# Gated linear-recurrence block, stick-breaking attention, output projection and final norm

A Trainium2 kernel in raw Bass, and a series of changes to it. Each change is traced through the code, then its result is given.

The kernel runs four phases: a gated recurrent block, its output projection, stick-breaking attention over 8 head pairs, and a last projection with a final norm. Weights stream as units through a four-slot ring, `stage`. The sync engine loads a slot, ACT writes `w_hi`, the vector engine writes the remainder `w_lo`, and PE multiplies the hi and lo parts in three matmuls. The counts `stage_full`, `hi_ready`, `lo_ready` and `w_used` order these steps, and in step q of a phase's loop ACT and the vector engine split unit q + 12. In attention, ACT takes sigmoids of the scores in PSUM, the vector engine scans them into suffix products, PE transposes the weights and applies the values, and Pool makes the masks and several lo parts.

## The inputs

The reference program's inputs, by name, type and shape:

~~~text
x: float32 [1, 512, 2048]
a_norm: float32 [1, 2048]
a_w_in: float32 [1, 2048, 5120]
a_conv_w: float32 [1, 4, 2560]
a_conv_b: float32 [1, 2560]
a_w_r: float32 [1, 10, 256, 256]
a_b_r: float32 [1, 2560]
a_w_i: float32 [1, 10, 256, 256]
a_b_i: float32 [1, 2560]
a_lambda: float32 [1, 2560]
a_w_out: float32 [1, 2560, 2048]
kv_norm: float32 [2048]
w_kv: float32 [2048, 4096]
b_norm: float32 [1, 2048]
b_w_in: float32 [1, 2048, 4096]
b_w_out: float32 [1, 2048, 2048]
final_norm: float32 [2048]
~~~

## The kernel

This version passes the check below. Parts that the changes do not touch are left out, as marked.

~~~python
from contextlib import ExitStack
import concourse.bass as bass
from concourse import mybir
F32 = mybir.dt.float32
F32R = mybir.dt.float32r
ACT = mybir.ActivationFunctionType
ALU = mybir.AluOpType
AX = mybir.AxisListType
P = 128
S = 512
D = 2048
R = 2560
KD = D // P
KR = R // P
TT = S // P
HEADS = 16
PAIRS = HEADS // 2
BLOCKS = 10
TAPS = 4
EPS = 1e-6
LRU_C = 8.0
SCALE = float(P) ** -0.5
MASKED = -1e30
RING = 4
AHEAD = 12
LOOK = AHEAD - RING
TURN = 10
N1, N2, N3, N4 = 36, 20, 32, 64
B1, B2, B3 = BLOCKS // 2, KD // 4, PAIRS
U1 = 0
U2 = U1 + N1 * B1
U3 = U2 + N2 * B2
U4 = U3 + N3 * B3
UEND = U4 + N4
C_CONV, C_CB, C_BR, C_BI, C_LAM, C_GA, C_GKV, C_GB = 0, 80, 100, 120, 140, 160, 176, 192
NC = 208
NORM_ROWS, A_ROWS, B_ROWS = (C_GA, 48), (0, 120), (C_BI, 40)
X_CHUNKS = (0, 2, 4, 8, 12, 16)
FULL_GROUPS, U_HALF, U_LAST = 3, 48, 56
Z_AT = {3: (4, 0), 2: (5, 0), 0: (5, 384), 1: (6, 0)}
WT_AT = {0: (4, 0), 1: (5, 0), 3: (5, 384), 2: (6, 0)}
W_OFF = {0: 0, 1: 128, 2: 384, 3: 768}
K_OFF = {0: 0, 1: 129, 2: 386, 3: 771}
WT_OFF = {0: 0, 1: 512, 3: 896, 2: 1024}
BANK_COLS = ((4, 0, 512), (5, 512, 512), (6, 1024, 256))
I_ORDER = (3, 2, 0, 1)
LOG1P_TERMS = (1 / 17, 1 / 15, 1 / 13, 1 / 11, 1 / 9, 1 / 7, 1 / 5, 1 / 3)
def build(nc, x, a_norm, a_w_in, a_conv_w, a_conv_b, a_w_r, a_b_r, a_w_i, a_b_i, a_lambda, a_w_out,
          kv_norm, w_kv, b_norm, b_w_in, b_w_out, final_norm, out):
    with ExitStack() as ctx:
        def sb(name, shape, dt=F32, scope=ctx):
            return scope.enter_context(nc.sbuf_tensor(name, shape, dt))
        def sem(name):
            return ctx.enter_context(nc.semaphore(name))
# ... lines 55 to 88 left out
            with ExitStack() as mem2:
                x1 = sb("x1", [P, 2, S], F32, mem2)
                sq = sb("sq", [P, 2, S], F32, mem2)
                acc = sb("acc", [P, S], F32, mem2)
        with ExitStack() as mem34:
            o_hi = sb("o_hi", [P, HEADS, S], F32R, mem34)
            o_lo = sb("o_lo", [P, HEADS, S], F32R, mem34)
            x1_f = sb("x1_f", [P, 4, S], F32, mem34)
            with ExitStack() as mem3:
                ident_r = sb("ident_r", [P, P], F32R, mem3)
                mask_r = sb("mask_r", [P, P], F32R, mem3)
                mask_f = sb("mask_f", [P, P], F32, mem3)
                q_hi = sb("q_hi", [P, 2, S], F32R, mem3)
                q_lo = sb("q_lo", [P, 2, S], F32R, mem3)
                k_hi = sb("k_hi", [P, 2, S], F32R, mem3)
                k_lo = sb("k_lo", [P, 2, S], F32R, mem3)
                v_hi = sb("v_hi", [P, TT, 2 * P], F32R, mem3)
                v_lo = sb("v_lo", [P, TT, 2 * P], F32R, mem3)
                sg = sb("sg", [P, 2, S], F32, mem3)
                kf = sb("kf", [P, 2, S], F32, mem3)
                keep = sb("keep", [P, 1284], F32, mem3)
# ... lines 110 to 118 left out
        ps = [ctx.enter_context(nc.psum_tensor(f"ps{b}", [P, S], F32)) for b in range(8)]
# ... lines 120 to 169 left out
        sg_ready = sem("sg_ready")
        qk_f = sem("qk_f")
        qk_hi_ready = sem("qk_hi_ready")
        qk_lo_ready = sem("qk_lo_ready")
        v_hi_ready = sem("v_hi_ready")
        v_lo_ready = sem("v_lo_ready")
        z_ready = sem("z_ready")
        sig_ready = sem("sig_ready")
        stick_ready = sem("stick_ready")
        wgt_ready = sem("wgt_ready")
        wt_turned = sem("wt_turned")
        wt_hi_ready = sem("wt_hi_ready")
        wt_lo_ready = sem("wt_lo_ready")
        pv_done = sem("pv_done")
        o_f = sem("o_f")
        o_hi_ready = sem("o_hi_ready")
        o_lo_ready = sem("o_lo_ready")
        x1_f_ready = sem("x1_f_ready")
        x1_f_used = sem("x1_f_used")
# ... lines 189 to 195 left out
        def f(ap):
            return ap.bitcast(F32)
        def gain_column(phase, j):
            if phase == 1:
                return C_GA + 2 * (j % 18 % 8) if j % 18 < 16 else None
            if phase == 3:
                return (C_GB if j // 8 < 2 else C_GKV) + 2 * (j % 8)
            return None
        def ahead(phase, n, last, q):
            u = q + AHEAD
            if u < n or not last:
                return phase, u % n, u
            return phase + 1, u - n, u
        block = ctx.enter_context(nc.Block())
        @block.sync
        def _(sp):
            def load(src, j, first, u):
                if not first:
                    sp.wait_ge(lo_ready, u - RING + 1)
                dst = stage[:, j % RING, :]
                if src.shape[0] == 2 * P:
                    dst = dst.rearrange("p (k c) -> p k c", k=2)
                    src = src.rearrange("(k p) c -> p k c", p=P)
                sp.dma_start(dst, src).then_inc(stage_full[j % RING], 16)
            def at(col, width=256):
                return bass.ds(col if isinstance(col, int) else sp.snap(col), width)
            def src1(n, j):
                j = j % 18
                if j >= 16:
                    w = a_w_r if j == 16 else a_w_i
                    return w[0, at(n, 1), :, :].rearrange("a r c -> (a r) c")
                return a_w_in[0, 256 * (j % 8):256 * (j % 8) + 256, at(n * 256 + (j // 8) * R)]
            def src3(p, j):
                w, half = ((b_w_in[0], 1), (b_w_in[0], 0), (w_kv, 0), (w_kv, 1))[j // 8]
                w = w.rearrange("r (n c) -> n r c", c=256)
                return w[at(p + half * PAIRS, 1), 256 * (j % 8):256 * (j % 8) + 256, :].rearrange("n r c -> (n r) c")
            def rows_of(dst, first, src, signal):
                sp.dma_start(dst[first:first + src.shape[0], :], src).then_inc(signal, 16)
            def load_x(c):
                a, b = P * X_CHUNKS[c], P * X_CHUNKS[c + 1]
                sp.dma_start(xraw[:, :, a:b], x_v[:, :, a:b]).then_inc(x_in[c], 16)
            def by_tile(v):
                return v.rearrange("a (t p) -> (a t) p", p=P)
            x_v = x.rearrange("b (t p) n -> p (b t) n", p=P)
            rows_of(rows_n, 0, by_tile(a_norm), norm_rows_in)
            load_x(0)
            rows_of(rows_n, 16, kv_norm.rearrange("(t p) -> t p", p=P), norm_rows_in)
            rows_of(rows_n, 32, by_tile(b_norm), norm_rows_in)
            load(src1(0, 0), 0, True, 0)
            for c in range(1, 4):
                load_x(c)
                load(src1(0, c), c, True, c)
            load_x(4)
            for dst, first, src in ((rows_a, 0, a_conv_w.rearrange("a k (t p) -> (a k t) p", p=P)),
                                    (rows_a, 80, by_tile(a_conv_b)), (rows_a, 100, by_tile(a_b_r)),
                                    (rows_b, 0, by_tile(a_b_i)), (rows_b, 20, by_tile(a_lambda))):
                rows_of(dst, first, src, rows_in)
            for j in range(RING, N1):
# ... lines 254 to 285 left out
        def _(pe):
            def product(dst, a_hi, a_lo, b_hi, b_lo, start, stop, check=True):
                for n, (a, b) in enumerate(((a_hi, b_hi), (a_hi, b_lo), (a_lo, b_hi))):
                    mm = pe.matmul(dst, a, b, start=start and n == 0, stop=stop and n == 2,
                                   skip_group_check=not check)
                return mm
            def unit_t(j, u, bank, m_hi, m_lo, k0, k_end):
                pe.wait_ge(lo_ready, u + 1)
                s = j % RING
                for kk in range(2):
                    for m in range(2):
                        c = 256 * kk + P * m
                        mm = product(ps[bank + m][:, :], w_hi[:, s, c:c + P], w_lo[:, s, c:c + P],
                                     m_hi[:, k0 + kk, :], m_lo[:, k0 + kk, :],
                                     k0 + kk == 0, k0 + kk == k_end - 1)
                mm.then_inc(w_used, 1)
            def turn_rows(rows, piece):
                c, n = piece
                return pe.transpose(ps[3][:, c:c + n], rows[0:n, :], ident[0:n, 0:n])
            def turn_x(k0):
                if k0 in X_CHUNKS:
                    pe.wait_ge(x_in[X_CHUNKS.index(k0)], 16)
                for k in (k0, k0 + 1):
                    if k >= 4:
                        pe.wait_ge(x_lo_ready, k - 3)
                    for t in range(TT):
                        mm = pe.transpose(ps[4 + k % 4][:, P * t:P * t + P], xraw[:, t, P * k:P * k + P],
                                          ident[:, :])
                    mm.then_inc(x_turned, 1)
            def spread(nth):
                pe.wait_ge(diag_ready, nth)
                pe.matmul(ps[4][:, :], ones[:, :], diag[:, :, :].rearrange("p t n -> p (t n)"),
                          start=True, stop=True).then_inc(rs_spread, 1)
            def unit1(it, j):
                u = it * N1 + (U1 + j)
                b, jj = j // 18, j % 18
                if jj < 16:
                    unit_t(j, u, 2 * (jj // 8), x_hi, x_lo, 2 * (jj % 8), KD)
                else:
                    if jj == 16:
                        pe.wait_ge(xc_lo_ready, it * 4 + (2 * b + 2))
                    unit_t(j, u, 4 + 2 * (jj - 16), xc_hi, xc_lo, 0, 2)
# ... lines 328 to 331 left out
            for j in range(8):
                if j < 7:
                    turn_x(2 * j + 2)
                if j == 3:
                    pe.wait_ge(table_ready, 1)
                    pe.wait_ge(rows_in, 16 * 5)
                    turn_rows(rows_a, A_ROWS)
# ... lines 339 to 355 left out
            def proj3(j, u):
                if j < 24:
                    unit_t(j, u, 2 * (j // 8 % 2), x_hi, x_lo, 2 * (j % 8), KD)
                    return
                pe.wait_ge(lo_ready, u + 1)
                s = j % RING
                for kk in range(2):
                    k = 2 * (j % 8) + kk
                    for t in range(TT):
                        mm = product(ps[2 + t // 2][:, 256 * (t % 2):256 * (t % 2) + 256],
                                     x_hi[:, k, P * t:P * t + P], x_lo[:, k, P * t:P * t + P],
                                     w_hi[:, s, 256 * kk:256 * kk + 256], w_lo[:, s, 256 * kk:256 * kk + 256],
                                     k == 0 and t % 2 == 0, k == KD - 1, check=False)
                mm.then_inc(w_used, 1)
            def scores(p, h):
                pe.wait_ge(qk_lo_ready, p * 4 + 4)
                if h == 1:
                    pe.wait_ge(wt_lo_ready, p * 6 + 3)
                for i in I_ORDER:
                    bank, c = Z_AT[i]
                    n = P * (i + 1)
                    product(ps[bank][:, c:c + n], q_hi[:, h, P * i:P * i + P], q_lo[:, h, P * i:P * i + P],
                            k_hi[:, h, 0:n], k_lo[:, h, 0:n], True, False, check=False)
                    mm = pe.matmul(ps[bank][:, c + n - P:c + n], ident_r[:, :], mask_r[:, :],
                                   start=False, stop=True, skip_group_check=True)
                    if i != 2:
                        mm.then_inc(z_ready, 1)
            def turn_weights(p, h):
                pe.wait_ge(wgt_ready, p * 8 + (4 * h + 4))
                for k in (0, 1, 3, 2):
                    bank, c = WT_AT[k]
                    for i in range(k, TT):
                        mm = pe.transpose(ps[bank][:, c + P * (i - k):c + P * (i - k) + P],
                                          wgt[:, W_OFF[i] + P * k:W_OFF[i] + P * k + P], ident[:, :])
                    if k != 1:
                        mm.then_inc(wt_turned, 1)
            def values(p, h):
                pe.wait_ge(wt_lo_ready, p * 6 + (3 * h + 3))
                pe.wait_ge(v_lo_ready, p * 4 + 4)
                if h == 1:
                    pe.wait_ge(o_f, p * 2 + 1)
                for k in range(TT):
                    a, n = WT_OFF[k], S - P * k
                    mm = product(ps[7][:, P * k:S], v_hi[:, k, P * h:P * h + P], v_lo[:, k, P * h:P * h + P],
                                 wt_hi[:, a:a + n], wt_lo[:, a:a + n], k == 0, k == TT - 1, check=False)
                mm.then_inc(pv_done, 1)
            for j in range(TURN):
                if j < 8:
                    pe.wait_ge(x1_lo_ready, 2 * j + 2)
                if j == 6:
                    pe.wait_ge(acc_step, 2 + KD)
                    for t in range(TT):
                        mm = pe.matmul(ps[5][:, t:t + 1], acc[:, P * t:P * t + P], ones[:, 0:1],
                                       start=True, stop=True)
                    mm.then_inc(stat_ready, 1)
                proj3(j, U3 + j)
            spread(2)
            pe.wait_ge(mask_made, 4)
            def pair_rest(p, next_unit):
                for j in range(TURN, N3 + TURN):
                    if j == 26:
                        scores(p, 0)
                    if j == 30:
                        turn_weights(p, 0)
                    if j == 32:
                        scores(p, 1)
                    if j == 34:
                        values(p, 0)
                    if j == 36:
                        turn_weights(p, 1)
                    if j == 38:
                        values(p, 1)
                    if j < 32:
                        proj3(j, p * N3 + (U3 + j))
                    else:
                        next_unit(j - 32)
            with pe.Fori(0, B3 - 1) as it:
                pair_rest(it, lambda j: proj3(j, it * N3 + (U3 + N3 + j)))
            def add_x1(bank, t, k0, n):
                for m in range(n):
                    mm = pe.matmul(bank[:, P * m:P * m + P], x1_f[:, (k0 + m) % 4, P * t:P * t + P], ident[:, :],
                                   is_transpose=True, start=m == 0, stop=False, skip_group_check=True)
                return mm
            def unit4(j):
# ... lines 440 to 445 left out
                if k == 0:
# ... lines 447 to 451 left out
                    if n == 4:
                        mm.then_inc(x1_f_used, 1)
                pe.wait_ge(lo_ready, U4 + j + 1)
                s, w = j % RING, 512 // heads
                for kk in range(heads):
                    for t in range(TT):
                        mm = product(ps[4 * (c % 2) + t][:, 0:w], o_hi[:, k + kk, P * t:P * t + P],
                                     o_lo[:, k + kk, P * t:P * t + P], w_hi[:, s, w * kk:w * kk + w],
                                     w_lo[:, s, w * kk:w * kk + w], False, k + kk == KD - 1, check=False)
                mm.then_inc(w_used, 1)
            def last_columns():
                pe.wait_ge(x1_f_ready, KD)
                for t in range(TT):
                    add_x1(ps[t], t, KD - 2, 2)
                    for j in range(8):
                        if t == 0:
                            pe.wait_ge(lo_ready, U4 + U_LAST + j + 1)
                        hi_w, lo_w = (last_hi, last_lo) if j < 4 else (w_hi, w_lo)
                        for kk in range(2):
                            k, c = 2 * j + kk, 256 * kk
                            mm = product(ps[t][:, 0:256], o_hi[:, k, P * t:P * t + P], o_lo[:, k, P * t:P * t + P],
                                         hi_w[:, j % 4, c:c + 256], lo_w[:, j % 4, c:c + 256],
                                         False, k == KD - 1, check=False)
                    mm.then_inc(tile_done, 1)
            pair_rest(B3 - 1, unit4)
            for j in range(TURN, U_LAST):
# ... lines 478 to 480 left out
        def _(act):
            def split_hi(phase, j, slot):
                col = gain_column(phase, j)
                if col is None:
                    nc.scalar.activation(w_hi[:, slot, :], stage[:, slot, :], ACT.Copy).then_inc(hi_ready, 1)
                    return
                nc.scalar.activation(w_hi[:, slot, 0:256], stage[:, slot, 0:256], ACT.Identity,
                                     scale=cT[:, col:col + 1])
                nc.scalar.activation(w_hi[:, slot, 256:512], stage[:, slot, 256:512], ACT.Identity,
                                     scale=cT[:, col + 1:col + 2]).then_inc(hi_ready, 1)
            def hi(phase, j, u):
                act.wait_ge(stage_full[u % RING], 16 * (u // RING + 1))
                if u >= RING:
                    act.wait_ge(w_used, u - RING + 1)
                split_hi(phase, j, u % RING)
            def hi_at(phase, n, base, it, last, q):
                ph, j, off = ahead(phase, n, last, q)
                slot = off % RING
                first = base + off - slot
                act.wait_ge(stage_full[slot], it * (4 * n) + (4 * first + 16))
                act.wait_ge(w_used, it * n + (base + off - RING + 1))
                split_hi(ph, j, slot)
            def x_parts(a, b):
                for k in range(a, b):
                    act.wait_ge(x_turned, k + 1)
                    nc.scalar.copy(x_hi[:, k, :], ps[4 + k % 4][:, :]).then_inc(x_hi_ready, 1)
            act.wait_ge(table_ready, 1)
            for j in range(8):
                x_parts(2 * j, 2 * j + 2)
                hi(1, j, U1 + j)
                if j == 4:
                    act.wait_ge(lam_exp, 1)
                    nc.scalar.activation(lam[:, 1, :], lam[:, 0, :], ACT.Exp, scale=-1.0).then_inc(lam_exp, 1)
                if j >= 1:
                    c = (j - 1) // 2
                    for t in (0, 1) if j % 2 else (2, 3):
                        xs = xraw[:, t, 512 * c:512 * c + 512]
                        nc.scalar.activation(xs, xs, ACT.Square, accum_out=ss5[:, t, c:c + 1]).then_inc(ss_ready, 1)
            hi(1, 8, U1 + 8)
            act.wait_ge(sqrt_in, 1)
            nc.scalar.activation(small[:, 1, :], small[:, 1, :], ACT.Sqrt).then_inc(sqrt_out, 1)
            for j in range(9, AHEAD):
                hi(1, j, U1 + j)
            def work1(it, pos):
                b = 1 if pos >= 26 else 0
                rel = pos - 18 * b
                if rel == 11:
                    for m in range(2):
# ... lines 529 to 534 left out
                if pos in range(18, 26) or pos in range(36, 44):
# ... lines 536 to 538 left out
                    if rel == 0:
                        act.wait_ge(w_used, it * N1 + (U1 + 18 * b + 18))
                        for m in range(2):
                            act.wait_ge(gate_ready, it * 4 + (2 * b + m + 1))
# ... lines 543 to 547 left out
                    if rel == 1:
# ... lines 549 to 555 left out
                        for m in range(2):
                            act.wait_ge(a_ready, it * 4 + (2 * b + m + 1))
                            nc.scalar.activation(rbuf[:, m, :], abuf[:, m, :], ACT.Square).then_inc(a2_ready, 1)
                    if rel == 3:
                        for m in range(2):
# ... lines 561 to 567 left out
            def body1(it, last):
                for q in range(N1):
                    hi_at(1, N1, U1, it, last, q)
                    work1(it, q + LOOK)
# ... lines 572 to 574 left out
            def work2(it, pos):
                for b in range(2):
                    if pos == 10 * b + 11:
                        for m in range(2):
                            act.wait_ge(res_step, it * 8 + (4 * b + m + 3))
                            act.wait_ge(acc_step, it * 4 + (2 * b + m + 1))
                            nc.scalar.activation(sq[:, m, :], x1[:, m, :], ACT.Square).then_inc(sq_ready, 1)
                            nc.scalar.copy(x_hi[:, bass.ds(it * 4 + (2 * b + m), 1), :],
                                           x1[:, m:m + 1, :]).then_inc(x1_hi_ready, 1)
            def body2(it, last):
                for q in range(N2):
                    hi_at(2, N2, U2, it, last, q)
                    work2(it, q + LOOK)
                    if last and q + LOOK == 26:
                        act.wait_ge(sqrt_in, 2)
                        nc.scalar.activation(small[:, 1, :], small[:, 1, :], ACT.Sqrt).then_inc(sqrt_out, 1)
# ... lines 591 to 593 left out
            def sticks(p, h, tiles):
                for i in tiles:
                    bank, c = Z_AT[i]
                    n = P * (i + 1)
                    act.wait_ge(z_ready, p * 6 + (3 * h + bank - 3))
                    nc.scalar.activation(keep[:, K_OFF[i]:K_OFF[i] + n], ps[bank][:, c:c + n], ACT.Sigmoid,
                                         scale=-SCALE).then_inc(sig_ready, 1)
                    nc.scalar.activation(wgt[:, W_OFF[i]:W_OFF[i] + n], ps[bank][:, c:c + n], ACT.Sigmoid,
                                         scale=SCALE).then_inc(sig_ready, 1)
            def turned_hi(p, h):
                for n, (bank, a, w) in enumerate(BANK_COLS):
                    act.wait_ge(wt_turned, p * 6 + (3 * h + n + 1))
                    nc.scalar.copy(wt_hi[:, a:a + w], ps[bank][:, 0:w]).then_inc(wt_hi_ready, 1)
            def out_hi(p, h):
                act.wait_ge(o_f, p * 2 + (h + 1))
                nc.scalar.copy(o_hi[:, bass.ds(p * 2 + h, 1), :], kf[:, h:h + 1, :]).then_inc(o_hi_ready, 1)
            def work3(p, pos):
# ... lines 611 to 615 left out
                for at, (dst, c) in ((15, (q_hi, 0)), (23, (k_hi, 2))):
                    if pos == at:
                        for m in range(2):
                            act.wait_ge(qk_f, p * 4 + (c + m + 1))
                            nc.scalar.copy(dst[:, m, :], kf[:, m, :]).then_inc(qk_hi_ready, 1)
                if pos == 31:
                    act.wait_ge(w_used, p * N3 + (U3 + N3))
                    for t in range(TT):
                        nc.scalar.activation(v_hi[:, t, :], ps[2 + t // 2][:, 256 * (t % 2):256 * (t % 2) + 256],
                                             ACT.Identity, scale=rs_tok[:, t:t + 1]).then_inc(v_hi_ready, 1)
                if pos in (25, 31):
                    sticks(p, pos // 31, (3, 2))
# ... lines 628 to 633 left out
            def body3(p, last):
                for q in range(N3):
                    if q + LOOK == 23:
                        work3(p, q + LOOK)
                    hi_at(3, N3, U3, p, last, q)
                    if q + LOOK != 23:
                        work3(p, q + LOOK)
            with act.Fori(0, B3 - 1) as it:
                body3(it, False)
            body3(B3 - 1, True)
            def square(bank, w, t, c, nth):
                act.wait_ge(x2_taken, nth)
                nc.scalar.activation(bank[:, 0:w], bank[:, 0:w], ACT.Square,
                                     accum_out=ss5[:, t, c:c + 1]).then_inc(x2_sq, 1)
            def squares(c):
                for t in range(TT):
                    square(ps[4 * (c % 2) + t], 512 if c < FULL_GROUPS else 256, t, c, TT * c + t + 1)
            for u in range(AHEAD, N4):
# ... lines 652 to 654 left out
                    split_hi(4, u, u % RING)
                elif u < U_LAST + 4:
                    nc.scalar.activation(last_hi[:, u % RING, :], stage[:, u % RING, :], ACT.Copy).then_inc(hi_ready, 1)
                else:
                    act.wait_ge(w_used, U4 + u - 8 + 1)
                    split_hi(4, u, u % RING)
                if u in (20, 36, 52):
                    squares((u - 20) // 16)
            squares(FULL_GROUPS)
            for t in range(TT):
                square(ps[t], 256, t, 4, 4 * TT + t + 1)
                act.wait_ge(sqrt_in, 3 + t)
                nc.scalar.activation(small[:, 1, t:t + 1], small[:, 1, t:t + 1], ACT.Sqrt).then_inc(sqrt_out, 1)
                act.wait_ge(rs_ready, 3 + t)
                nc.scalar.activation(x2[:, t, 0:D // 2], x2[:, t, 0:D // 2], ACT.Identity,
                                     scale=rs_tok[:, t:t + 1]).then_inc(scaled_a, 1)
        @block.vector
        def _(dve):
            own = [0]
            def link(ins):
                own[0] += 1
                ins.then_inc(dve_small, 1)
                dve.wait_ge(dve_small, own[0])
            def lo(phase, j, slot, u):
                dve.wait_ge(hi_ready, u + 1)
                col = gain_column(phase, j)
                if col is None:
                    nc.vector.tensor_tensor(w_lo[:, slot, :], stage[:, slot, :], f(w_hi[:, slot, :]),
                                            ALU.subtract).then_inc(lo_ready, 1)
                    return
                nc.vector.scalar_tensor_tensor(w_lo[:, slot, 0:256], stage[:, slot, 0:256], cT[:, col:col + 1],
                                               f(w_hi[:, slot, 0:256]), ALU.mult, ALU.subtract)
                nc.vector.scalar_tensor_tensor(w_lo[:, slot, 256:512], stage[:, slot, 256:512],
                                               cT[:, col + 1:col + 2], f(w_hi[:, slot, 256:512]),
                                               ALU.mult, ALU.subtract).then_inc(lo_ready, 1)
            def lo_at(phase, n, base, it, last, q):
                ph, j, off = ahead(phase, n, last, q)
                lo(ph, j, off % RING, it * n + (base + off))
            def rsqrt(total, mean, root, tmp, dst, nth):
                link(nc.vector.tensor_scalar(mean, total, 1.0 / D, EPS, ALU.mult, ALU.add))
                nc.vector.reciprocal(root, mean).then_inc(sqrt_in, 1)
                dve.wait_ge(sqrt_out, nth)
                link(nc.vector.tensor_tensor(tmp, root, root, ALU.mult))
                link(nc.vector.tensor_tensor(tmp, tmp, mean, ALU.mult))
                link(nc.vector.tensor_scalar(tmp, tmp, -0.5, 1.5, ALU.mult, ALU.add))
                nc.vector.tensor_tensor(dst, root, tmp, ALU.mult).then_inc(rs_ready, 1)
                dve.wait_ge(rs_ready, nth)
            def diagonals():
                for t in range(TT):
                    ins = nc.vector.tensor_scalar(diag[:, t, :], ident[:, :], rs_tok[:, t:t + 1], None, ALU.mult)
                ins.then_inc(diag_ready, 1)
            def take_rb(nth):
                dve.wait_ge(rs_spread, nth)
                nc.vector.tensor_copy(rb[:, :], ps[4][:, :]).then_inc(rb_ready, 1)
                dve.wait_ge(rb_ready, nth)
            def x_parts(a, b):
                for k in range(a, b):
                    dve.wait_ge(x_hi_ready, k + 1)
                    nc.vector.tensor_tensor(x_lo[:, k, :], ps[4 + k % 4][:, :], f(x_hi[:, k, :]),
                                            ALU.subtract).then_inc(x_lo_ready, 1)
            def table(piece, nth):
                c, n = piece
                dve.wait_ge(rows_turned, nth)
                return nc.vector.tensor_copy(cT[:, c:c + n], ps[3][:, c:c + n])
            table(NORM_ROWS, 1).then_inc(table_ready, 1)
            absl, e, s, s2, po, mx = (lam[:, n, :] for n in range(6))
            for j in range(8):
                x_parts(2 * j, 2 * j + 2)
                if j == 0:
                    dve.wait_ge(table_ready, 1)
                lo(1, j, j % RING, U1 + j)
                if j == 3:
                    table((0, C_GA), 2).then_inc(table_ready, 1)
                    dve.wait_ge(table_ready, 2)
                    lm = cT[:, C_LAM:C_LAM + KR]
                    link(nc.vector.tensor_scalar(mx, lm, -1.0, 0.0, ALU.mult, ALU.max))
                    nc.vector.scalar_tensor_tensor(absl, mx, 2.0, lm, ALU.mult, ALU.add).then_inc(lam_exp, 1)
            lo(1, 8, 8 % RING, U1 + 8)
            dve.wait_ge(x_turned, KD)
            for t in (2, 3):
# ... lines 735 to 754 left out
            def work1(it, pos):
                for b in range(2):
                    rel = pos - 18 * b
                    t0 = it * 4 + 2 * b
                    if rel == 8:
                        dve.wait_ge(w_used, it * N1 + (U1 + 18 * b + 8))
                        for m in range(2):
                            nc.vector.tensor_tensor(ib[:, m, :], ps[m][:, :], rb[:, :],
# ... lines 763 to 812 left out
            def body1(it, last):
                for q in range(N1):
                    lo_at(1, N1, U1, it, last, q)
                    work1(it, q + LOOK)
# ... lines 817 to 843 left out
            def body2(it, last):
                for q in range(N2):
                    lo_at(2, N2, U2, it, last, q)
                    work2(it, q + LOOK)
                    if last and q + LOOK == 26:
                        dve.wait_ge(stat_ready, 1)
                        rsqrt(ps[5][:, 0:TT], small[:, 0, :], small[:, 1, :], small[:, 2, :], rs_tok[:, :], 2)
                        diagonals()
            with dve.Fori(0, B2 - 1) as it:
                body2(it, False)
            body2(B2 - 1, True)
            take_rb(2)
            def sticks(p, h, tiles):
                for i in tiles:
                    n, idx = P * (i + 1), I_ORDER.index(i)
                    a, w = K_OFF[i], W_OFF[i]
                    dve.wait_ge(sig_ready, p * 16 + (8 * h + 2 * idx + 2))
                    back = keep[:, a + n - 1::-1] if a == 0 else keep[:, a + n - 1:a - 1:-1]
                    nc.vector.tensor_tensor_scan(back, back, back, 1.0, ALU.mult, ALU.bypass).then_inc(stick_ready, 1)
                for i in tiles:
                    n, idx = P * (i + 1), I_ORDER.index(i)
                    a, w = K_OFF[i], W_OFF[i]
                    dve.wait_ge(stick_ready, p * 8 + (4 * h + idx + 1))
                    nc.vector.tensor_tensor(wgt[:, w:w + n], wgt[:, w:w + n], keep[:, a + 1:a + 1 + n],
                                            ALU.mult).then_inc(wgt_ready, 1)
            def turned_lo(p, h):
                for n, (bank, a, w) in enumerate(BANK_COLS):
                    dve.wait_ge(wt_hi_ready, p * 6 + (3 * h + n + 1))
                    nc.vector.tensor_tensor(wt_lo[:, a:a + w], ps[bank][:, 0:w], f(wt_hi[:, a:a + w]),
                                            ALU.subtract).then_inc(wt_lo_ready, 1)
            def out_f(p, h):
                dve.wait_ge(pv_done, p * 2 + (h + 1))
                dve.wait_ge(qk_lo_ready, p * 4 + 4)
                nc.vector.tensor_tensor(kf[:, h, :], ps[7][:, :], sg[:, h, :], ALU.mult).then_inc(o_f, 1)
# ... lines 878 to 911 left out
            def body3(p, last):
                for q in range(N3):
                    if q + LOOK == 23:
                        work3(p, q + LOOK)
                    lo_at(3, N3, U3, p, last, q)
                    if q + LOOK != 23:
                        work3(p, q + LOOK)
            with dve.Fori(0, B3 - 1) as it:
                body3(it, False)
            body3(B3 - 1, True)
            def take(bank, t, c, w):
                nc.vector.tensor_tensor(x2[:, t, c:c + w], bank[:, 0:w], g_fin[:, c:c + w],
                                        ALU.mult).then_inc(x2_taken, 1)
            for u in range(AHEAD, N4):
                if U_LAST <= u < U_LAST + 4:
                    dve.wait_ge(hi_ready, U4 + u + 1)
                    nc.vector.tensor_tensor(last_lo[:, u % RING, :], stage[:, u % RING, :],
                                            f(last_hi[:, u % RING, :]), ALU.subtract).then_inc(lo_ready, 1)
                else:
                    lo(4, u, u % RING, U4 + u)
                if u in (20, 36, 52):
                    c = (u - 20) // 16
                    if c == 0:
                        dve.wait_ge(g_fin_in, 16)
                    dve.wait_ge(w_used, U4 + KD * (c + 1))
                    for t in range(TT):
                        take(ps[4 * (c % 2) + t], t, 512 * c, 512)
            dve.wait_ge(w_used, U4 + U_LAST)
            for t in range(TT):
                take(ps[4 * (FULL_GROUPS % 2) + t], t, 512 * FULL_GROUPS, 256)
            for t in range(TT):
                dve.wait_ge(tile_done, t + 1)
                take(ps[t], t, D - 256, 256)
                dve.wait_ge(x2_sq, 4 * TT + t + 1)
                one = slice(t, t + 1)
                link(nc.vector.tensor_reduce(ss[:, one], ss5[:, t, :], AX.X, ALU.add))
                rsqrt(ss[:, one], small[:, 0, one], small[:, 1, one], small[:, 2, one], rs_tok[:, one], 3 + t)
                nc.vector.tensor_scalar(x2[:, t, D // 2:D], x2[:, t, D // 2:D], rs_tok[:, one], None,
                                        ALU.mult).then_inc(scaled_b, 1)
        @block.gpsimd
        def _(pool):
            nc.gpsimd.memset(ident[:, :], 0.0).then_inc(id_made, 1)
            nc.gpsimd.memset(ones[:, :], 1.0).then_inc(id_made, 1)
            pool.wait_ge(id_made, 2)
            nc.gpsimd.affine_select(out=ident[:, :], in_=ident[:, :], compare_op=ALU.not_equal, fill=1.0, base=0,
                                    pattern=[[-1, P]], channel_multiplier=1).then_inc(id_made, 1)
            pool.wait_ge(diag_ready, 1)
            nc.gpsimd.memset(xbp[:, :, 0:3], 0.0).then_inc(y_lo_ready, 1)
            with pool.Fori(0, BLOCKS) as n:
                for m in range(2):
                    pool.wait_ge(xc_hi_ready, n * 2 + (m + 1))
                    nc.gpsimd.tensor_tensor(xc_lo[:, m, :], xc[:, m, :], f(xc_hi[:, m, :]),
                                            ALU.subtract).then_inc(xc_lo_ready, 1)
                for m in range(2):
                    pool.wait_ge(ri_ready, n * 4 + (m + 3))
                    nc.gpsimd.tensor_tensor(ib[:, m, :], ib[:, m, :], xc[:, m, :], ALU.mult).then_inc(ix_ready, 1)
                for m in range(2):
                    pool.wait_ge(y_hi_ready, n * 2 + (m + 1))
                    nc.gpsimd.tensor_tensor(y_lo[:, bass.ds(n * 2 + m, 1), :], gate[:, m:m + 1, :],
                                            f(y_hi[:, bass.ds(n * 2 + m, 1), :]),
                                            ALU.subtract).then_inc(y_lo_ready, 1)
            for half in range(2):
                nc.gpsimd.memset(acc[:, 256 * half:256 * half + 256], 0.0).then_inc(acc_step, 1)
            with pool.Fori(0, KD // 2) as n:
                for m in range(2):
                    pool.wait_ge(sq_ready, n * 2 + (m + 1))
                    pool.wait_ge(acc_step, n * 2 + (m + 2))
                    nc.gpsimd.tensor_tensor(acc[:, :], acc[:, :], sq[:, m, :], ALU.add).then_inc(acc_step, 1)
            def x1_parts(c):
                if c:
                    pool.wait_ge(x1_f_used, c)
                for n in range(4):
                    nc.gpsimd.tensor_tensor(x1_f[:, n, :], f(x_hi[:, 4 * c + n, :]), f(x_lo[:, 4 * c + n, :]),
                                            ALU.add).then_inc(x1_f_ready, 1)
            pool.wait_ge(diag_ready, 2)
            nc.gpsimd.memset(keep[:, :], 1.0).then_inc(o_lo_ready, 1)
            nc.gpsimd.memset(mask_f[:, :], 0.0).then_inc(mask_made, 1)
            pool.wait_ge(mask_made, 1)
            nc.gpsimd.affine_select(out=mask_f[:, :], in_=mask_f[:, :], compare_op=ALU.is_gt, fill=MASKED,
                                    base=0, pattern=[[-1, P]], channel_multiplier=1).then_inc(mask_made, 1)
            pool.wait_ge(mask_made, 2)
            nc.gpsimd.tensor_copy(ident_r[:, :], ident[:, :]).then_inc(mask_made, 1)
            nc.gpsimd.tensor_copy(mask_r[:, :], mask_f[:, :]).then_inc(mask_made, 1)
            x1_parts(0)
            with pool.Fori(0, PAIRS) as p:
                for dst, src, c in ((q_lo, q_hi, 0), (k_lo, k_hi, 2)):
                    for m in range(2):
                        pool.wait_ge(qk_hi_ready, p * 4 + (c + m + 1))
                        nc.gpsimd.tensor_tensor(dst[:, m, :], kf[:, m, :], f(src[:, m, :]),
                                                ALU.subtract).then_inc(qk_lo_ready, 1)
                for h in range(2):
                    pool.wait_ge(o_hi_ready, p * 2 + (h + 1))
                    nc.gpsimd.tensor_tensor(o_lo[:, bass.ds(p * 2 + h, 1), :], kf[:, h:h + 1, :],
                                            f(o_hi[:, bass.ds(p * 2 + h, 1), :]),
                                            ALU.subtract).then_inc(o_lo_ready, 1)
            for c in range(1, 4):
                x1_parts(c)
_INS = ["x", "a_norm", "a_w_in", "a_conv_w", "a_conv_b", "a_w_r", "a_b_r", "a_w_i", "a_b_i", "a_lambda",
        "a_w_out", "kv_norm", "w_kv", "b_norm", "b_w_in", "b_w_out", "final_norm"]
def kernel(**inputs):
# ... lines 1012 to 1018 left out
    for name in _INS:
        a = _np.ascontiguousarray(inputs[name])
        arrays[f"in_{name}"] = a
        args.append(nc.dram_tensor(f"in_{name}", a.shape, _mybir.dt.from_np(a.dtype), kind="ExternalInput").ap())
    args.append(nc.dram_tensor("out_0", (1, S, D), f32, kind="ExternalOutput").ap())
# ... lines 1024 to 1027 left out
~~~

## The check

Each version is built for the chip and then run in the instruction-level simulator with its race detector on. The run must end, and the outputs must be finite and agree with the reference within bounds. A version can fail by a data race (a PSUM bank conflict among them), a semaphore race, a deadlock, NaN or inf, wrong values, a read of memory that it has not written, or a refusal by the build. The simulator fills memory that was never written with NaN and refuses most reads of bytes that still belong to an earlier tile.

## Change 1, to the kernel above

~~~diff
--- before.py
+++ after.py
@@ -718,11 +718,12 @@
                 return nc.vector.tensor_copy(cT[:, c:c + n], ps[3][:, c:c + n])
             table(NORM_ROWS, 1).then_inc(table_ready, 1)
             absl, e, s, s2, po, mx = (lam[:, n, :] for n in range(6))
+            dve.wait_ge(table_ready, 1)
+            lo(1, 0, 0, U1)
             for j in range(8):
                 x_parts(2 * j, 2 * j + 2)
-                if j == 0:
-                    dve.wait_ge(table_ready, 1)
-                lo(1, j, j % RING, U1 + j)
+                if j:
+                    lo(1, j, j % RING, U1 + j)
                 if j == 3:
                     table((0, C_GA), 2).then_inc(table_ready, 1)
                     dve.wait_ge(table_ready, 2)
@@ -853,6 +854,7 @@
                 body2(it, False)
             body2(B2 - 1, True)
             take_rb(2)
+            dve.wait_ge(mask_made, 3)
             def sticks(p, h, tiles):
                 for i in tiles:
                     n, idx = P * (i + 1), I_ORDER.index(i)
~~~

The change moves the vector engine's `lo(1, 0, 0, U1)` ahead of the first `x_parts` call and adds a vector wait for `mask_made` to reach 3 after `take_rb(2)`. Two things are to be checked: whether `hi_ready` can reach 1 without any `x_lo_ready` increment from the vector engine, and whether Pool can bring `mask_made` to 3 without work that the vector engine issues after that wait.

ACT's first work after `table_ready` 1 is `x_parts(0, 2)`, then `hi(1, 0, U1)`. The copies wait for `x_turned` 1 and 2, and `turn_x` asks for `x_lo_ready` only when `k >= 4`. `hi` waits for `stage_full[0]` at 16 and skips `w_used`, because u = 0 is below `RING`. The vector engine raises `table_ready` itself with the instruction just before its own wait. So `hi_ready` reaches 1 with no `x_lo_ready` increment, the moved `lo` proceeds, and `x_parts(0, 2)` then finds its `x_hi_ready` counts.

Pool raises `mask_made` with the `mask_f` memset, the `affine_select` and the `ident_r` copy, which makes 3. The wait in front of them is `diag_ready` 2, raised by the second `diagonals()`, issued in the last `body2` before `take_rb(2)`. That `diagonals()` follows `stat_ready` 1, which PE gives after `acc_step` 2 + 16 = 18: two memsets and sixteen adds. Pool's accumulation loop is thus finished, and Pool needs nothing issued after the new wait.

Verdict: it passes the check.

Result: the version passed the check.

## Change 2, on top of change 1

~~~diff
--- before.py
+++ after.py
@@ -3,6 +3,7 @@
 from concourse import mybir
 F32 = mybir.dt.float32
 F32R = mybir.dt.float32r
+BF16 = mybir.dt.bfloat16
 ACT = mybir.ActivationFunctionType
 ALU = mybir.AluOpType
 AX = mybir.AxisListType
@@ -20,7 +21,7 @@
 EPS = 1e-6
 LRU_C = 8.0
 SCALE = float(P) ** -0.5
-MASKED = -1e30
+MASKED = -2.0 ** 100
 RING = 4
 AHEAD = 12
 LOOK = AHEAD - RING
@@ -95,8 +96,8 @@
             o_lo = sb("o_lo", [P, HEADS, S], F32R, mem34)
             x1_f = sb("x1_f", [P, 4, S], F32, mem34)
             with ExitStack() as mem3:
-                ident_r = sb("ident_r", [P, P], F32R, mem3)
-                mask_r = sb("mask_r", [P, P], F32R, mem3)
+                ident_b = sb("ident_b", [P, P], BF16, mem3)
+                mask_b = sb("mask_b", [P, P], BF16, mem3)
                 mask_f = sb("mask_f", [P, P], F32, mem3)
                 q_hi = sb("q_hi", [P, 2, S], F32R, mem3)
                 q_lo = sb("q_lo", [P, 2, S], F32R, mem3)
@@ -238,10 +239,10 @@
                 return v.rearrange("a (t p) -> (a t) p", p=P)
             x_v = x.rearrange("b (t p) n -> p (b t) n", p=P)
             rows_of(rows_n, 0, by_tile(a_norm), norm_rows_in)
+            load(src1(0, 0), 0, True, 0)
             load_x(0)
             rows_of(rows_n, 16, kv_norm.rearrange("(t p) -> t p", p=P), norm_rows_in)
             rows_of(rows_n, 32, by_tile(b_norm), norm_rows_in)
-            load(src1(0, 0), 0, True, 0)
             for c in range(1, 4):
                 load_x(c)
                 load(src1(0, c), c, True, c)
@@ -376,7 +377,7 @@
                     n = P * (i + 1)
                     product(ps[bank][:, c:c + n], q_hi[:, h, P * i:P * i + P], q_lo[:, h, P * i:P * i + P],
                             k_hi[:, h, 0:n], k_lo[:, h, 0:n], True, False, check=False)
-                    mm = pe.matmul(ps[bank][:, c + n - P:c + n], ident_r[:, :], mask_r[:, :],
+                    mm = pe.matmul(ps[bank][:, c + n - P:c + n], ident_b[:, :], mask_b[:, :],
                                    start=False, stop=True, skip_group_check=True)
                     if i != 2:
                         mm.then_inc(z_ready, 1)
@@ -505,9 +506,13 @@
                     act.wait_ge(x_turned, k + 1)
                     nc.scalar.copy(x_hi[:, k, :], ps[4 + k % 4][:, :]).then_inc(x_hi_ready, 1)
             act.wait_ge(table_ready, 1)
+            hi(1, 0, U1)
             for j in range(8):
                 x_parts(2 * j, 2 * j + 2)
-                hi(1, j, U1 + j)
+                if j:
+                    hi(1, j, U1 + j)
+                if j == 7:
+                    hi(1, 8, U1 + 8)
                 if j == 4:
                     act.wait_ge(lam_exp, 1)
                     nc.scalar.activation(lam[:, 1, :], lam[:, 0, :], ACT.Exp, scale=-1.0).then_inc(lam_exp, 1)
@@ -516,7 +521,6 @@
                     for t in (0, 1) if j % 2 else (2, 3):
                         xs = xraw[:, t, 512 * c:512 * c + 512]
                         nc.scalar.activation(xs, xs, ACT.Square, accum_out=ss5[:, t, c:c + 1]).then_inc(ss_ready, 1)
-            hi(1, 8, U1 + 8)
             act.wait_ge(sqrt_in, 1)
             nc.scalar.activation(small[:, 1, :], small[:, 1, :], ACT.Sqrt).then_inc(sqrt_out, 1)
             for j in range(9, AHEAD):
@@ -661,8 +665,11 @@
                 if u in (20, 36, 52):
                     squares((u - 20) // 16)
             squares(FULL_GROUPS)
+            act.wait_ge(lo_ready, UEND)
             for t in range(TT):
-                square(ps[t], 256, t, 4, 4 * TT + t + 1)
+                act.wait_ge(tile_done, t + 1)
+                nc.scalar.activation(stage[:, 0, 0:256], ps[t][:, 0:256], ACT.Square,
+                                     accum_out=ss5[:, t, 4:5]).then_inc(x2_sq, 1)
                 act.wait_ge(sqrt_in, 3 + t)
                 nc.scalar.activation(small[:, 1, t:t + 1], small[:, 1, t:t + 1], ACT.Sqrt).then_inc(sqrt_out, 1)
                 act.wait_ge(rs_ready, 3 + t)
@@ -690,9 +697,11 @@
             def lo_at(phase, n, base, it, last, q):
                 ph, j, off = ahead(phase, n, last, q)
                 lo(ph, j, off % RING, it * n + (base + off))
-            def rsqrt(total, mean, root, tmp, dst, nth):
+            def rsqrt(total, mean, root, tmp, dst, nth, meanwhile=None):
                 link(nc.vector.tensor_scalar(mean, total, 1.0 / D, EPS, ALU.mult, ALU.add))
                 nc.vector.reciprocal(root, mean).then_inc(sqrt_in, 1)
+                if meanwhile:
+                    meanwhile()
                 dve.wait_ge(sqrt_out, nth)
                 link(nc.vector.tensor_tensor(tmp, root, root, ALU.mult))
                 link(nc.vector.tensor_tensor(tmp, tmp, mean, ALU.mult))
@@ -854,7 +863,6 @@
                 body2(it, False)
             body2(B2 - 1, True)
             take_rb(2)
-            dve.wait_ge(mask_made, 3)
             def sticks(p, h, tiles):
                 for i in tiles:
                     n, idx = P * (i + 1), I_ORDER.index(i)
@@ -942,12 +950,12 @@
             for t in range(TT):
                 take(ps[4 * (FULL_GROUPS % 2) + t], t, 512 * FULL_GROUPS, 256)
             for t in range(TT):
-                dve.wait_ge(tile_done, t + 1)
-                take(ps[t], t, D - 256, 256)
                 dve.wait_ge(x2_sq, 4 * TT + t + 1)
                 one = slice(t, t + 1)
                 link(nc.vector.tensor_reduce(ss[:, one], ss5[:, t, :], AX.X, ALU.add))
-                rsqrt(ss[:, one], small[:, 0, one], small[:, 1, one], small[:, 2, one], rs_tok[:, one], 3 + t)
+                rsqrt(ss[:, one], small[:, 0, one], small[:, 1, one], small[:, 2, one], rs_tok[:, one], 3 + t,
+                      lambda: take(ps[t], t, D - 256, 256))
+                dve.wait_ge(x2_taken, 4 * TT + t + 1)
                 nc.vector.tensor_scalar(x2[:, t, D // 2:D], x2[:, t, D // 2:D], rs_tok[:, one], None,
                                         ALU.mult).then_inc(scaled_b, 1)
         @block.gpsimd
@@ -992,8 +1000,8 @@
             nc.gpsimd.affine_select(out=mask_f[:, :], in_=mask_f[:, :], compare_op=ALU.is_gt, fill=MASKED,
                                     base=0, pattern=[[-1, P]], channel_multiplier=1).then_inc(mask_made, 1)
             pool.wait_ge(mask_made, 2)
-            nc.gpsimd.tensor_copy(ident_r[:, :], ident[:, :]).then_inc(mask_made, 1)
-            nc.gpsimd.tensor_copy(mask_r[:, :], mask_f[:, :]).then_inc(mask_made, 1)
+            nc.gpsimd.tensor_copy(ident_b[:, :], ident[:, :]).then_inc(mask_made, 1)
+            nc.gpsimd.tensor_copy(mask_b[:, :], mask_f[:, :]).then_inc(mask_made, 1)
             x1_parts(0)
             with pool.Fori(0, PAIRS) as p:
                 for dst, src, c in ((q_lo, q_hi, 0), (k_lo, k_hi, 2)):
~~~

The change makes the mask matmul's operands bfloat16, reorders the first weight unit's load and split, and rearranges the closing square, `take` and rsqrt steps. Two things are to be checked: whether the last squares' writes to `stage[:, 0, 0:256]` and accesses to `ps[t]` are ordered against all others there, and whether `hi(1, 8, U1 + 8)` can get its `w_used` count before the squares now behind it.

`act.wait_ge(lo_ready, UEND)` precedes the closing loop, with `UEND` = 516 + 64 = 580. `lo_ready` rises once per unit, so 580 means every read of `stage` by the vector engine is done, and each of those waited on `hi_ready` for ACT's read. Before the next square reuses the columns, ACT waits for `sqrt_in` 3 + t, raised behind the vector engine's wait for `x2_sq` 17 + t.

In `ps[t]`, PE's last product raises `tile_done` t + 1, the square waits for it, and `take` stands behind `x2_sq` 17 + t. No two engines meet in that bank, as the Trainium skill's PSUM page requires. The square now writes `stage`, so `take` still reads the product, and the `x2_taken` wait of 17 + t covers the scaling.

`hi(1, 8, U1 + 8)` waits for `w_used` 8 - 4 + 1 = 5. Unit 4 needs `lo_ready` 5 and the hi and lo parts of x tiles 8 and 9, which ACT and the vector engine issue in their `j == 4` passes. The squares behind it raise only `ss_ready`, which no printed PE line awaits.

Verdict: it passes the check.

Result: the version passed the check.

## Change 3, on top of change 2

~~~diff
--- before.py
+++ after.py
@@ -3,7 +3,6 @@
 from concourse import mybir
 F32 = mybir.dt.float32
 F32R = mybir.dt.float32r
-BF16 = mybir.dt.bfloat16
 ACT = mybir.ActivationFunctionType
 ALU = mybir.AluOpType
 AX = mybir.AxisListType
@@ -21,7 +20,6 @@
 EPS = 1e-6
 LRU_C = 8.0
 SCALE = float(P) ** -0.5
-MASKED = -2.0 ** 100
 RING = 4
 AHEAD = 12
 LOOK = AHEAD - RING
@@ -96,9 +94,8 @@
             o_lo = sb("o_lo", [P, HEADS, S], F32R, mem34)
             x1_f = sb("x1_f", [P, 4, S], F32, mem34)
             with ExitStack() as mem3:
-                ident_b = sb("ident_b", [P, P], BF16, mem3)
-                mask_b = sb("mask_b", [P, P], BF16, mem3)
-                mask_f = sb("mask_f", [P, P], F32, mem3)
+                masked = sb("masked", [P, S], F32, mem3)
+                seen = sb("seen", [P, P], F32, mem3)
                 q_hi = sb("q_hi", [P, 2, S], F32R, mem3)
                 q_lo = sb("q_lo", [P, 2, S], F32R, mem3)
                 k_hi = sb("k_hi", [P, 2, S], F32R, mem3)
@@ -177,6 +174,7 @@
         z_ready = sem("z_ready")
         sig_ready = sem("sig_ready")
         stick_ready = sem("stick_ready")
+        wgt_masked = sem("wgt_masked")
         wgt_ready = sem("wgt_ready")
         wt_turned = sem("wt_turned")
         wt_hi_ready = sem("wt_hi_ready")
@@ -375,10 +373,8 @@
                 for i in I_ORDER:
                     bank, c = Z_AT[i]
                     n = P * (i + 1)
-                    product(ps[bank][:, c:c + n], q_hi[:, h, P * i:P * i + P], q_lo[:, h, P * i:P * i + P],
-                            k_hi[:, h, 0:n], k_lo[:, h, 0:n], True, False, check=False)
-                    mm = pe.matmul(ps[bank][:, c + n - P:c + n], ident_b[:, :], mask_b[:, :],
-                                   start=False, stop=True, skip_group_check=True)
+                    mm = product(ps[bank][:, c:c + n], q_hi[:, h, P * i:P * i + P], q_lo[:, h, P * i:P * i + P],
+                                 k_hi[:, h, 0:n], k_lo[:, h, 0:n], True, True, check=False)
                     if i != 2:
                         mm.then_inc(z_ready, 1)
             def turn_weights(p, h):
@@ -411,7 +407,6 @@
                     mm.then_inc(stat_ready, 1)
                 proj3(j, U3 + j)
             spread(2)
-            pe.wait_ge(mask_made, 4)
             def pair_rest(p, next_unit):
                 for j in range(TURN, N3 + TURN):
                     if j == 26:
@@ -863,17 +858,20 @@
                 body2(it, False)
             body2(B2 - 1, True)
             take_rb(2)
+            dve.wait_ge(mask_made, 3)
             def sticks(p, h, tiles):
                 for i in tiles:
                     n, idx = P * (i + 1), I_ORDER.index(i)
                     a, w = K_OFF[i], W_OFF[i]
                     dve.wait_ge(sig_ready, p * 16 + (8 * h + 2 * idx + 2))
                     back = keep[:, a + n - 1::-1] if a == 0 else keep[:, a + n - 1:a - 1:-1]
-                    nc.vector.tensor_tensor_scan(back, back, back, 1.0, ALU.mult, ALU.bypass).then_inc(stick_ready, 1)
+                    nc.vector.tensor_tensor_scan(back, back, masked[:, S - 1:S - 1 - n if n < S else None:-1], 1.0,
+                                                 ALU.mult, ALU.max).then_inc(stick_ready, 1)
                 for i in tiles:
                     n, idx = P * (i + 1), I_ORDER.index(i)
                     a, w = K_OFF[i], W_OFF[i]
                     dve.wait_ge(stick_ready, p * 8 + (4 * h + idx + 1))
+                    dve.wait_ge(wgt_masked, p * 8 + (4 * h + idx + 1))
                     nc.vector.tensor_tensor(wgt[:, w:w + n], wgt[:, w:w + n], keep[:, a + 1:a + 1 + n],
                                             ALU.mult).then_inc(wgt_ready, 1)
             def turned_lo(p, h):
@@ -987,6 +985,9 @@
                     pool.wait_ge(sq_ready, n * 2 + (m + 1))
                     pool.wait_ge(acc_step, n * 2 + (m + 2))
                     nc.gpsimd.tensor_tensor(acc[:, :], acc[:, :], sq[:, m, :], ALU.add).then_inc(acc_step, 1)
+            def below_diagonal(block, fill):
+                return nc.gpsimd.affine_select(out=block, in_=block, compare_op=ALU.is_gt, fill=fill, base=0,
+                                               pattern=[[-1, P]], channel_multiplier=1)
             def x1_parts(c):
                 if c:
                     pool.wait_ge(x1_f_used, c)
@@ -995,13 +996,12 @@
                                             ALU.add).then_inc(x1_f_ready, 1)
             pool.wait_ge(diag_ready, 2)
             nc.gpsimd.memset(keep[:, :], 1.0).then_inc(o_lo_ready, 1)
-            nc.gpsimd.memset(mask_f[:, :], 0.0).then_inc(mask_made, 1)
-            pool.wait_ge(mask_made, 1)
-            nc.gpsimd.affine_select(out=mask_f[:, :], in_=mask_f[:, :], compare_op=ALU.is_gt, fill=MASKED,
-                                    base=0, pattern=[[-1, P]], channel_multiplier=1).then_inc(mask_made, 1)
+            nc.gpsimd.memset(masked[:, :], 0.0).then_inc(mask_made, 1)
+            nc.gpsimd.memset(seen[:, :], 1.0).then_inc(mask_made, 1)
             pool.wait_ge(mask_made, 2)
-            nc.gpsimd.tensor_copy(ident_b[:, :], ident[:, :]).then_inc(mask_made, 1)
-            nc.gpsimd.tensor_copy(mask_b[:, :], mask_f[:, :]).then_inc(mask_made, 1)
+            below_diagonal(masked[:, S - P:S], 1.0)
+            below_diagonal(seen[:, :], 0.0).then_inc(mask_made, 1)
+            pool.wait_ge(mask_made, 3)
             x1_parts(0)
             with pool.Fori(0, PAIRS) as p:
                 for dst, src, c in ((q_lo, q_hi, 0), (k_lo, k_hi, 2)):
@@ -1009,6 +1009,11 @@
                         pool.wait_ge(qk_hi_ready, p * 4 + (c + m + 1))
                         nc.gpsimd.tensor_tensor(dst[:, m, :], kf[:, m, :], f(src[:, m, :]),
                                                 ALU.subtract).then_inc(qk_lo_ready, 1)
+                for h in range(2):
+                    for idx, i in enumerate(I_ORDER):
+                        pool.wait_ge(sig_ready, p * 16 + (8 * h + 2 * idx + 2))
+                        diagonal = wgt[:, W_OFF[i] + P * i:W_OFF[i] + P * i + P]
+                        nc.gpsimd.tensor_tensor(diagonal, diagonal, seen[:, :], ALU.mult).then_inc(wgt_masked, 1)
                 for h in range(2):
                     pool.wait_ge(o_hi_ready, p * 2 + (h + 1))
                     nc.gpsimd.tensor_tensor(o_lo[:, bass.ds(p * 2 + h, 1), :], kf[:, h:h + 1, :],
~~~

The change replaces the mask matmul with a `max` against `masked` in the vector scan and a Pool multiply of `wgt` diagonal blocks by `seen`. Two things are to be checked: whether Pool's waits on `sig_ready` for both heads can be met before it issues any `o_lo` work of that pair, and whether the reversed `masked` slice lines up with `back` so that masked positions hold 1.

In each pair Pool issues four `qk_lo_ready` subtractions, eight diagonal multiplies, then `o_lo`. The fourth subtraction releases `scores(p, 0)`, whose sigmoids raise `sig_ready` by 8. Pool's first four multiplies raise `wgt_masked` by 4, the vector products raise `wgt_ready` by 4, `turn_weights(p, 0)` runs, and `wt_lo_ready` at p * 6 + 3 releases `scores(p, 1)` and the other 8. No link of that chain uses `o_lo`, so both heads' waits clear first.

Element r of `back` is key column n - 1 - r, and the slice supplies `masked` column S - 1 - r. For r below 128 both are column 127 - r of their last block. There the select keeps 0 where the row exceeds the column and fills 1 elsewhere; earlier columns hold 0. A product of sigmoids from 1.0 never exceeds 1, so `max` gives 1 at masked positions and changes nothing else. `seen` is 0 there.

`mask_made` 3 covers both selects: the Trainium skill's GPSIMD page has each core start an instruction after its share of the previous one.

Verdict: it passes the check.

Result: the version passed the check.

## Change 4, on top of change 2

~~~diff
--- before.py
+++ after.py
@@ -3,7 +3,6 @@
 from concourse import mybir
 F32 = mybir.dt.float32
 F32R = mybir.dt.float32r
-BF16 = mybir.dt.bfloat16
 ACT = mybir.ActivationFunctionType
 ALU = mybir.AluOpType
 AX = mybir.AxisListType
@@ -21,7 +20,6 @@
 EPS = 1e-6
 LRU_C = 8.0
 SCALE = float(P) ** -0.5
-MASKED = -2.0 ** 100
 RING = 4
 AHEAD = 12
 LOOK = AHEAD - RING
@@ -96,9 +94,8 @@
             o_lo = sb("o_lo", [P, HEADS, S], F32R, mem34)
             x1_f = sb("x1_f", [P, 4, S], F32, mem34)
             with ExitStack() as mem3:
-                ident_b = sb("ident_b", [P, P], BF16, mem3)
-                mask_b = sb("mask_b", [P, P], BF16, mem3)
-                mask_f = sb("mask_f", [P, P], F32, mem3)
+                masked = sb("masked", [P, S], F32, mem3)
+                seen = sb("seen", [P, P], F32, mem3)
                 q_hi = sb("q_hi", [P, 2, S], F32R, mem3)
                 q_lo = sb("q_lo", [P, 2, S], F32R, mem3)
                 k_hi = sb("k_hi", [P, 2, S], F32R, mem3)
@@ -177,6 +174,7 @@
         z_ready = sem("z_ready")
         sig_ready = sem("sig_ready")
         stick_ready = sem("stick_ready")
+        wgt_masked = sem("wgt_masked")
         wgt_ready = sem("wgt_ready")
         wt_turned = sem("wt_turned")
         wt_hi_ready = sem("wt_hi_ready")
@@ -375,10 +373,8 @@
                 for i in I_ORDER:
                     bank, c = Z_AT[i]
                     n = P * (i + 1)
-                    product(ps[bank][:, c:c + n], q_hi[:, h, P * i:P * i + P], q_lo[:, h, P * i:P * i + P],
-                            k_hi[:, h, 0:n], k_lo[:, h, 0:n], True, False, check=False)
-                    mm = pe.matmul(ps[bank][:, c + n - P:c + n], ident_b[:, :], mask_b[:, :],
-                                   start=False, stop=True, skip_group_check=True)
+                    mm = product(ps[bank][:, c:c + n], q_hi[:, h, P * i:P * i + P], q_lo[:, h, P * i:P * i + P],
+                                 k_hi[:, h, 0:n], k_lo[:, h, 0:n], True, True, check=False)
                     if i != 2:
                         mm.then_inc(z_ready, 1)
             def turn_weights(p, h):
@@ -411,7 +407,6 @@
                     mm.then_inc(stat_ready, 1)
                 proj3(j, U3 + j)
             spread(2)
-            pe.wait_ge(mask_made, 4)
             def pair_rest(p, next_unit):
                 for j in range(TURN, N3 + TURN):
                     if j == 26:
@@ -727,12 +722,11 @@
                 return nc.vector.tensor_copy(cT[:, c:c + n], ps[3][:, c:c + n])
             table(NORM_ROWS, 1).then_inc(table_ready, 1)
             absl, e, s, s2, po, mx = (lam[:, n, :] for n in range(6))
-            dve.wait_ge(table_ready, 1)
-            lo(1, 0, 0, U1)
             for j in range(8):
                 x_parts(2 * j, 2 * j + 2)
-                if j:
-                    lo(1, j, j % RING, U1 + j)
+                if j == 0:
+                    dve.wait_ge(table_ready, 1)
+                lo(1, j, j % RING, U1 + j)
                 if j == 3:
                     table((0, C_GA), 2).then_inc(table_ready, 1)
                     dve.wait_ge(table_ready, 2)
@@ -869,11 +863,13 @@
                     a, w = K_OFF[i], W_OFF[i]
                     dve.wait_ge(sig_ready, p * 16 + (8 * h + 2 * idx + 2))
                     back = keep[:, a + n - 1::-1] if a == 0 else keep[:, a + n - 1:a - 1:-1]
-                    nc.vector.tensor_tensor_scan(back, back, back, 1.0, ALU.mult, ALU.bypass).then_inc(stick_ready, 1)
+                    nc.vector.tensor_tensor_scan(back, back, masked[:, S - 1:S - 1 - n if n < S else None:-1], 1.0,
+                                                 ALU.mult, ALU.max).then_inc(stick_ready, 1)
                 for i in tiles:
                     n, idx = P * (i + 1), I_ORDER.index(i)
                     a, w = K_OFF[i], W_OFF[i]
                     dve.wait_ge(stick_ready, p * 8 + (4 * h + idx + 1))
+                    dve.wait_ge(wgt_masked, p * 8 + (4 * h + idx + 1))
                     nc.vector.tensor_tensor(wgt[:, w:w + n], wgt[:, w:w + n], keep[:, a + 1:a + 1 + n],
                                             ALU.mult).then_inc(wgt_ready, 1)
             def turned_lo(p, h):
@@ -987,6 +983,9 @@
                     pool.wait_ge(sq_ready, n * 2 + (m + 1))
                     pool.wait_ge(acc_step, n * 2 + (m + 2))
                     nc.gpsimd.tensor_tensor(acc[:, :], acc[:, :], sq[:, m, :], ALU.add).then_inc(acc_step, 1)
+            def below_diagonal(block, fill):
+                return nc.gpsimd.affine_select(out=block, in_=block, compare_op=ALU.is_gt, fill=fill, base=0,
+                                               pattern=[[-1, P]], channel_multiplier=1)
             def x1_parts(c):
                 if c:
                     pool.wait_ge(x1_f_used, c)
@@ -995,13 +994,12 @@
                                             ALU.add).then_inc(x1_f_ready, 1)
             pool.wait_ge(diag_ready, 2)
             nc.gpsimd.memset(keep[:, :], 1.0).then_inc(o_lo_ready, 1)
-            nc.gpsimd.memset(mask_f[:, :], 0.0).then_inc(mask_made, 1)
-            pool.wait_ge(mask_made, 1)
-            nc.gpsimd.affine_select(out=mask_f[:, :], in_=mask_f[:, :], compare_op=ALU.is_gt, fill=MASKED,
-                                    base=0, pattern=[[-1, P]], channel_multiplier=1).then_inc(mask_made, 1)
+            nc.gpsimd.memset(masked[:, :], 0.0).then_inc(mask_made, 1)
+            nc.gpsimd.memset(seen[:, :], 1.0).then_inc(mask_made, 1)
             pool.wait_ge(mask_made, 2)
-            nc.gpsimd.tensor_copy(ident_b[:, :], ident[:, :]).then_inc(mask_made, 1)
-            nc.gpsimd.tensor_copy(mask_b[:, :], mask_f[:, :]).then_inc(mask_made, 1)
+            below_diagonal(masked[:, S - P:S], 1.0)
+            below_diagonal(seen[:, :], 0.0).then_inc(mask_made, 1)
+            pool.wait_ge(mask_made, 3)
             x1_parts(0)
             with pool.Fori(0, PAIRS) as p:
                 for dst, src, c in ((q_lo, q_hi, 0), (k_lo, k_hi, 2)):
@@ -1009,6 +1007,11 @@
                         pool.wait_ge(qk_hi_ready, p * 4 + (c + m + 1))
                         nc.gpsimd.tensor_tensor(dst[:, m, :], kf[:, m, :], f(src[:, m, :]),
                                                 ALU.subtract).then_inc(qk_lo_ready, 1)
+                for h in range(2):
+                    for idx, i in enumerate(I_ORDER):
+                        pool.wait_ge(sig_ready, p * 16 + (8 * h + 2 * idx + 2))
+                        diagonal = wgt[:, W_OFF[i] + P * i:W_OFF[i] + P * i + P]
+                        nc.gpsimd.tensor_tensor(diagonal, diagonal, seen[:, :], ALU.mult).then_inc(wgt_masked, 1)
                 for h in range(2):
                     pool.wait_ge(o_hi_ready, p * 2 + (h + 1))
                     nc.gpsimd.tensor_tensor(o_lo[:, bass.ds(p * 2 + h, 1), :], kf[:, h:h + 1, :],
~~~

The change moves masking from the matmul into a scan against `masked` and a Pool multiply by `seen`, and returns the vector engine's first `lo` to after `x_parts(0, 2)`. Two things are to be checked: whether the scan's read of `masked` is ordered after Pool's writes through `qk_lo_ready`, `z_ready` and `sig_ready`, and whether Pool's `sig_ready` waits for both heads can be met before its `o_lo` work.

Pool's select of `seen` raises `mask_made` to 3 behind the select of `masked`, and each Pool core starts an instruction only after its share of the one before. `pool.wait_ge(mask_made, 3)` then stands ahead of `x1_parts(0)` and the pair loop, so every `qk_lo_ready` increment follows both writes. At p = 0, `scores` waits for `qk_lo_ready` 4, ACT waits for `z_ready` 1 for tile 3, and the scan waits for `sig_ready` 2. Each link is a completion count, so the scan reads finished `masked`. PE's wait for 4 is gone, which fits a total of 3.

Of Pool's work in the pair, head 0's eight `sig_ready` counts need only the `qk_lo_ready` subtractions. Head 1's need `wt_lo_ready` p * 6 + 3, fed by `wgt_ready` and by Pool's first four `wgt_masked` increments. `o_lo` lies behind all eight multiplies and feeds none of these steps.

ACT issues `hi(1, 0, U1)` and `x_parts(0, 2)` needing only `table_ready` 1 from the vector engine, so its `x_parts` and the `lo` after it both find their counts.

Verdict: it passes the check.

Result: the version passed the check.
